# A change to a kernel

A Trainium2 kernel in Tile. Each change is traced through the code before it is run; then its result is given, and at the end why.

## The inputs

From the reference program:

~~~python
D_MODEL = 1024
BATCH = 1
SEQ = 2048
DEPTH = 1
CHUNK = 64
D_MIX = D_MODEL
N_MIXERS = 4
GROUP_W = D_MIX // N_MIXERS
S5_CH = 16
S5_G = GROUP_W // S5_CH
S5_P = 64
RW_HD = 64
RW_H = GROUP_W // RW_HD
RW_W_LORA = 64
RW_A_LORA = 64
RW_G_LORA = 128
RW_IN = 3 * GROUP_W + RW_W_LORA + RW_A_LORA + RW_G_LORA
RW_GN_EPS = 64e-5
SB_HD = 64
SB_H = GROUP_W // SB_HD
SB_QBLOCK = 128
ML_HD = 64
ML_H = GROUP_W // ML_HD
ML_CONV = 4
D_FF = 2816
FFN_CONV = 3
LN_EPS = 1e-5
DN_ALPHA = (2 * DEPTH) ** 0.25
DN_BETA = (8 * DEPTH) ** -0.25
IN_SIZES = (GROUP_W, RW_IN, GROUP_W, GROUP_W, GROUP_W, GROUP_W, GROUP_W, GROUP_W, GROUP_W, ML_H, ML_H)
N_IN = sum(IN_SIZES)
RW_SIZES = (GROUP_W, GROUP_W, GROUP_W, RW_W_LORA, RW_A_LORA, RW_G_LORA)
kernel_name = 'hybrid_s5_rwkv7_stickbreak_mlstm_convffn'
_first_inputs = setup_inputs
_narrow_inputs = setup_inputs
~~~

The reference program's inputs, by name, type and shape:

~~~text
x: float32 [1, 2048, 1024]
ln_in_g: float32 [1024]
ln_in_b: float32 [1024]
w_in: float32 [1, 1024, 3080]
s5_lambda_re: float32 [1, 16, 64]
s5_lambda_im: float32 [1, 16, 64]
s5_log_dt: float32 [1, 16]
s5_b_re: float32 [1, 16, 64, 16]
s5_b_im: float32 [1, 16, 64, 16]
s5_c_re: float32 [1, 16, 16, 64]
s5_c_im: float32 [1, 16, 16, 64]
s5_d: float32 [1, 256]
s5_w_glu: float32 [1, 256, 256]
s5_b_glu: float32 [1, 256]
rw_mu: float32 [1, 1024]
rw_w0: float32 [1, 256]
rw_w2: float32 [1, 64, 256]
rw_a0: float32 [1, 256]
rw_a2: float32 [1, 64, 256]
rw_g2: float32 [1, 128, 256]
rw_k_k: float32 [1, 256]
rw_k_a: float32 [1, 256]
rw_r_k: float32 [1, 4, 64]
rw_ln_g: float32 [1, 256]
rw_ln_b: float32 [1, 256]
ml_conv_w: float32 [1, 4, 512]
ml_conv_b: float32 [1, 512]
ml_b_i: float32 [1, 4]
ml_b_f: float32 [1, 4]
ml_ln_g: float32 [1, 256]
w_out: float32 [1, 1024, 1024]
ln1_g: float32 [1, 1024]
ln1_b: float32 [1, 1024]
ffn_w_up: float32 [1, 1024, 5632]
ffn_conv_w: float32 [1, 3, 2816]
ffn_conv_b: float32 [1, 2816]
ffn_w_down: float32 [1, 2816, 1024]
ln2_g: float32 [1, 1024]
ln2_b: float32 [1, 1024]
~~~

## The kernel

This version passes the check below. Parts that the changes do not touch are left out, as marked.

~~~python
import math
from contextlib import ExitStack, nullcontext
import concourse.bass as bass
import concourse.tile as tile
from concourse import mybir
from concourse.masks import make_identity
from concourse._compat import with_exitstack
F32 = mybir.dt.float32
F32R = mybir.dt.float32r
AF = mybir.ActivationFunctionType
ALU = mybir.AluOpType
AX = mybir.AxisListType
PSUM = bass.MemoryType.PSUM
# ... lines 14 to 16 left out
TB = 512
# ... lines 18 to 32 left out
def r32(ap):
    return ap.bitcast(F32)
class K:
    def __init__(self, ctx, tc, a, seq):
# ... lines 37 to 40 left out
        self.const = ctx.enter_context(tc.tile_pool(name="const", bufs=1))
        self.dram = ctx.enter_context(tc.tile_pool(name="dram", bufs=1, space=DRAM))
        self.ps = ctx.enter_context(tc.tile_pool(name="ps", bufs=1, space=PSUM))
# ... lines 44 to 47 left out
    def load_ffn_conv(self):
        nc, a = self.nc, self.a
        self.ffn_cw = self.const.tile([128, NFF, 3], F32, name="ffn_cw")
        for j in range(3):
            FCQ(nc).dma_start(self.ffn_cw[:, :, j], a["ffn_conv_w"][0, j].rearrange("(f p) -> p f", p=128))
        self.ffn_cb = self.const.tile([128, NFF], F32, name="ffn_cb")
        FCQ(nc).dma_start(self.ffn_cb, a["ffn_conv_b"][0].rearrange("(f p) -> p f", p=128))
    def psum(self, tag, bufs, name=None, shape=None):
        if tag == "mm":
            self.mmi += 1
            tag, bufs = f"m{self.mmi % self.mmn}", 1
        return self.ps.tile(shape or [128, 512], F32, tag=tag, bufs=bufs, name=name or tag)
    def rsqrt(self, pool, out, var, eps):
# ... lines 61 to 63 left out
        nc.gpsimd.tensor_scalar(t, var, eps, None, op0=ALU.add)
        nc.gpsimd.tensor_tensor(out, t, self.mhalf.to_broadcast([128, n]), op=ALU.pow)
    def layer_norm(self, pool, out, src, g, b, tmp, e1=None, e2=None):
        nc = self.nc
        st = pool.tile([128, 2, 6], F32, tag="ln_st", name="ln_st")
# ... lines 69 to 78 left out
        (e2 or nc.gpsimd).tensor_tensor(out, tmp, b, op=ALU.add)
# ... lines 80 to 83 left out
    def split(self, hi, lo, src, eng="act"):
        nc = self.nc
        if eng == "act":
            nc.scalar.copy(hi, src)
        else:
            nc.vector.tensor_copy(hi, src)
        nc.vector.tensor_tensor(lo, src, r32(hi), op=ALU.subtract)
    def transposed_split(self, src_tiles, hi, lo, tag="a", ks=range(KD)):
        nc = self.nc
        for k in ks:
            p = self.psum(tag, 2, name="tp_ps")
            for t, s in enumerate(src_tiles):
                nc.tensor.transpose(p[:, t * 128:(t + 1) * 128], s[:, k * 128:(k + 1) * 128], self.ident)
            self.split(hi[:, k, :], lo[:, k, :], p)
def load_w(K_, pool, src, c0, n, tag, bufs, rows=D, eng="act", dma=None,
# ... lines 99 to 104 left out
    for o in range(0, n, step):
        for k in range(0, kt, ks):
            cs, kk = slice(o, o + step), slice(k, k + ks)
            raw = (rawpool or pool).tile([128, ks, step], F32, tag=rtag or tag + "r", bufs=rbufs or bufs, name="wraw")
            (dma or nc.sync).dma_start(raw, src.rearrange("(k p) n -> p k n", p=128)[:, kk, c0 + o:c0 + o + step])
            if eng == "act":
                nc.scalar.copy(hi[:, kk, cs], raw)
            else:
                (nc.gpsimd if eng == "pool" else nc.vector).tensor_copy(hi[:, kk, cs], raw)
            (lo_eng or nc.vector).tensor_tensor(lo[:, kk, cs], raw, r32(hi[:, kk, cs]), op=ALU.subtract)
    return hi, lo
def mm3(nc, ps, pairs, start=True, **kw):
    n = len(pairs)
    for i, (lh, ll, rh, rl) in enumerate(pairs):
        nc.tensor.matmul(ps, lh, rh, start=start and i == 0, stop=False, **kw)
        nc.tensor.matmul(ps, lh, rl, start=False, stop=False, **kw)
        nc.tensor.matmul(ps, ll, rh, start=False, stop=i == n - 1, **kw)
def load_wo(K_, st):
    c = st.enter_context(K_.tc.tile_pool(name="oc", bufs=1, reuse_waits="tile", side="right"))
    ws = [load_w(K_, c, K_.a["w_out"][0], i * 512, 512, f"wo{i}", 1, rtag="y", rbufs=3, piece=128)
          for i in range(2)]
    def load_y(ti):
        y = c.tile([128, KD, 128], F32R, tag="y", bufs=3, name="y")
        K_.nc.sync.dma_start(r32(y), K_.yT_d.rearrange("(k p) t -> p k t", p=128)[:, :, ti * 128:ti * 128 + 128])
        yh = c.tile([128, KD, 128], F32R, tag="yh", bufs=2, name="yh")
        K_.split(yh, y, r32(y))
        return y, yh
    return ws, load_y, load_y(0)
def phase_o(K_, wo):
    tc, nc, a = K_.tc, K_.nc, K_.a
    ws, load_y, ny = wo
    nt = 4 * K_.ntb
    with tc.tile_pool(name="ow", bufs=2, reuse_waits="tile") as w:
        def load(ti):
            h = w.tile([128, D], F32, tag="h", bufs=4, name="h")
            nc.sync.dma_start(h, a["x"][0, ti * 128:ti * 128 + 128, :])
            return h
# ... lines 142 to 160 stand in the diff
            G(T[7], r[:, 1], r[:, 0], op=ALU.subtract)
            G(T[4], q[:, 1], T[6], op=ALU.subtract)
            for i, t in ((5, T[5]), (7, T[7]), (3, r[:, 1]), (6, T[6]), (4, T[4])):
                put(i, t)
        nxt, last = load(0), None
        gi = K_.bcast_row(w, a["ln_in_g"], D, "ln_in_g", OBQ)
        bi = K_.bcast_row(w, a["ln_in_b"], D, "ln_in_b", OBQ)
        nc.scalar.mul(gi, gi, ALPHA)
        nc.scalar.mul(bi, bi, ALPHA)
        for ti in range(nt):
            t0 = ti * 128
            y, yh = ny
            h, nxt = nxt, load(ti + 1) if ti + 1 < nt else None
            if ti + 1 < nt:
                ny = load_y(ti + 1)
            if ti == 0:
                g = K_.bcast_row(w, a["ln1_g"][0], D, "ln1_g", OBQ)
                b = K_.bcast_row(w, a["ln1_b"][0], D, "ln1_b", OBQ)
            nc.scalar.activation(h, h, AF.Identity, scale=K_.lnst[:, ti, 1:2], bias=K_.lnst[:, ti, 0:1])
            nc.gpsimd.tensor_tensor(h, h, gi, op=ALU.mult)
            nc.vector.tensor_tensor(h, h, bi, op=ALU.add)
            for d in range(2):
                p = K_.psum("mm", 3)
                mm3(nc, p, [(yh[:, k, :], y[:, k, :], ws[d][0][:, k, :], ws[d][1][:, k, :]) for k in range(KD)])
                ds = slice(d * 512, (d + 1) * 512)
                nc.vector.tensor_tensor(h[:, ds], h[:, ds], p, op=ALU.add)
            if last:
                channels(*last)
            K_.layer_norm(w, h, h, g, b, h, e2=OE2(nc, ti))
            nc.sync.dma_start(K_.h1_d[t0:t0 + 128, :], h)
            last = (ti, h)
        channels(*last)
def proj_cm(K_, wt, hT, ps):
    mm3(K_.nc, ps, [(wt[0][:, k, :], wt[1][:, k, :], hT[k][0], hT[k][1]) for k in range(KD)])
def proj_tm(K_, wt, hT, ps, i):
    ts = slice(i * 128, (i + 1) * 128)
    mm3(K_.nc, ps, [(hT[k][0][:, ts], hT[k][1][:, ts], wt[0][:, k, :], wt[1][:, k, :]) for k in range(KD)])
def mlstm_conv(K_, w, ps, halo, wts, bias):
# ... lines 199 to 202 left out
    nc.scalar.activation(cv, ps, AF.Identity, bias=bias, scale=wts[:, h:h + 1])
    for d in range(h - 1, -1, -1):
        o, wd = h - d, wts[:, d:d + 1]
        STT(cv[:, o:], ps[:, 0:TB - o], wd, cv[:, o:], op0=ALU.mult, op1=ALU.add)
        STT(cv[:, 0:o], halo[:, d:], wd, cv[:, 0:o], op0=ALU.mult, op1=ALU.add)
    nc.vector.tensor_copy(halo, ps[:, TB - h:])
    return cv
def phase_p(K_, st, st5):
# ... lines 211 to 213 left out
    c = st.enter_context(tc.tile_pool(name="pc", bufs=1, reuse_waits="tile", side="right"))
    w = st.enter_context(tc.tile_pool(name="pw", bufs=2, reuse_waits="tile", side="right"))
    if True:
# ... lines 217 to 220 left out
        def layer_in(tb):
            xs = []
            for i in range(4):
                ti = tb * 4 + i
                x = w.tile([128, D], F32, tag="x", bufs=4, name="x")
                nc.sync.dma_start(x, a["x"][0, ti * 128:ti * 128 + 128, :])
# ... lines 227 to 231 left out
                rs, nm = K_.lnst[:, ti, 1:2], K_.lnst[:, ti, 0:1]
                K_.rsqrt(w, rs, mv[:, 1:2], LN_EPS)
                STT(nm, mv[:, 0:1], -1.0, rs, op0=ALU.mult, op1=ALU.mult)
                TS(x, x, mv[:, 0:1], rs, op0=ALU.subtract, op1=ALU.mult)
# ... lines 236 to 238 left out
            for k in range(KD):
# ... lines 240 to 243 left out
                TS(u, p, g[:, k:k + 1], b[:, k:k + 1], op0=ALU.mult, op1=ALU.add)
                nc.scalar.copy(hi[:, k, :], u)
                last = (nc.gpsimd if k % 2 else nc.vector).tensor_tensor(lo[:, k, :], u, r32(hi[:, k, :]),
                                                                         op=ALU.subtract)
            K_.hold = last.ins
            nc.sync.dma_start(K_.hT_d[tb, 0], r32(hi))
            nc.sync.dma_start(K_.hT_d[tb, 1], r32(lo))
# ... lines 251 to 256 left out
        TS(omu, mu, -1.0, 1.0, op0=ALU.mult, op1=ALU.add)
# ... lines 258 to 262 left out
        EV = lambda bufs=4, dt=F32: w.tile([128, TB], dt, tag="ev", bufs=bufs, name="ev")
        for tb in range(K_.ntb):
            tcs = slice(tb * TB, (tb + 1) * TB)
            def cm(c0):
                wt = load_w(K_, w, w_in, c0, 128, "wc", PWB, rawpool=w, rtag="raw", rbufs=PRB, lo_eng=nc.gpsimd, dma=PWQ(nc))
# ... lines 268 to 270 left out
            def mixed(s):
# ... lines 272 to 274 left out
                STT(t[:, 1:], p[:, 0:TB - 1], mu[:, s:s + 1], t[:, 1:], op0=ALU.mult, op1=ALU.add)
                STT(t[:, 0:1], rhalo[:, s:s + 1], mu[:, s:s + 1], t[:, 0:1], op0=ALU.mult, op1=ALU.add)
                nc.vector.tensor_copy(rhalo[:, s:s + 1], p[:, TB - 1:])
                return t
            for hf in range(2):
                p = cm(OFF_S5 + hf * 128)
                zp = EV()
                nc.scalar.copy(zp.rearrange("p (j n) -> p j n", j=S5J), p.rearrange("p (n j) -> p j n", j=S5J))
# ... lines 283 to 285 left out
            for hp in range(2):
                ps_ = slice(hp * 128, (hp + 1) * 128)
                for q, (rows, bias) in enumerate(((slice(0, 64), w0), (slice(64, 128), a0))):
# ... lines 289 to 293 left out
            if tb == 0:
                K_.s5 = s5_setup(K_, st5.enter_context(tc.tile_pool(name="5c", bufs=1, reuse_waits="tile")))
# ... lines 296 to 304 left out
            yield
def phase_q(K_, st):
# ... lines 307 to 309 left out
    c = st.enter_context(tc.tile_pool(name="qc", bufs=1, reuse_waits="tile", side="right"))
    w = st.enter_context(tc.tile_pool(name="qw", bufs=2, reuse_waits="tile", side="right"))
# ... lines 312 to 322 left out
    EV = lambda bufs=3, dt=F32: w.tile([128, TB], dt, tag="ev", bufs=bufs, name="ev")
    for tb in range(K_.ntb):
        tcs = slice(tb * TB, (tb + 1) * TB)
        hT = []
        for q in range(4):
            hq = [w.tile([128, 2, TB], F32R, tag=f"hT{i}", bufs=4, name=f"hT{i}") for i in range(2)]
            for i in range(2):
                HTQ(nc).dma_start(r32(hq[i]), K_.hT_d[tb, i][:, 2 * q:2 * q + 2, :])
            hT += [(hq[0][:, k, :], hq[1][:, k, :]) for k in range(2)]
        def cm(c0):
            wt = load_w(K_, w, w_in, c0, 128, "wc", 2, rawpool=w, rtag="raw", rbufs=QRB, kpiece=4, eng=QENG, lo_eng=nc.gpsimd)
# ... lines 334 to 336 left out
        for i in range(4):
# ... lines 338 to 342 left out
            yield
        for i in range(2):
# ... lines 345 to 347 left out
            yield
# ... lines 349 to 353 left out
        yield
        for c0, dst in ((OFF_MLV, K_.xv_d), (OFF_SBV, K_.sv_d)):
            for hf in range(2):
                t = EV()
                nc.scalar.copy(t, cm(c0 + hf * 128))
# ... lines 359 to 363 left out
                nc.scalar.copy(v[:, :, 0:64], p.rearrange("p (n d) -> p n d", d=64))
# ... lines 365 to 368 left out
                yield
        for q, off in enumerate((OFF_SBK, OFF_SBQ)):
            for hp in range(2):
                p = cm(off + hp * 128)
                kh, kl = EV(dt=F32R), EV(dt=F32R)
                if q:
                    nc.scalar.mul(kh, p, 0.125)
                    STT(kl, p, 0.125, r32(kh), op0=ALU.mult, op1=ALU.subtract)
                else:
                    K_.split(kh, kl, p)
                nc.sync.dma_start(K_.sk_d[q, 0, hp, :, tcs], r32(kh))
                nc.sync.dma_start(K_.sk_d[q, 1, hp, :, tcs], r32(kl))
                yield
def phase_s(K_, st):
    tc, nc, a = K_.tc, K_.nc, K_.a
    nkb = K_.seq // 128
    c = st.enter_context(tc.tile_pool(name="sc", bufs=1, reuse_waits="tile"))
    w = st.enter_context(tc.tile_pool(name="sw", bufs=2, reuse_waits="tile"))
# ... lines 387 to 401 left out
    def scores(u, q):
        n, i = u["n"], u["i"]
        ns, lg = slice(TB - n, TB), K_.psum("a", 2)
# ... lines 405 to 407 left out
        nc.tensor.matmul(lgn, q[1], kt, start=False, stop=not u["first"])
        if u["first"]:
# ... lines 410 to 415 left out
        back = slice(TB, TB - n - 1 if n < TB else None, -1)
        p = u["prev"]
        nc.vector.tensor_tensor_scan(af[:, back], r[:, back], zero.to_broadcast([128, n + 1]),
                                     p["af"][:, TB - p["n"]:TB - p["n"] + 1] if p else 1.0, op0=ALU.mult, op1=ALU.add)
        (nc.gpsimd if i % 4 in WPP else nc.vector).tensor_tensor(be[:, ns], be[:, ns], af[:, TB - n + 1:], op=ALU.mult)
        u.update(be=be, af=af)
    def flip(u):
# ... lines 423 to 427 left out
        if i % 4 in EVA:
            nc.scalar.copy(wt[:, 0:n], p[:, 0:n])
# ... lines 430 to 432 left out
    def values(u):
        nonlocal last
# ... lines 435 to 439 left out
        with tc.issue_after(last) if last is not None else nullcontext():
            for j in range(nb):
                kb = u["k0"] // 128 + j
                m = nc.tensor.matmul(o, v[:, kb, h * 64:h * 64 + 64], u["wt"][:, j * 128:(j + 1) * 128],
                                     start=u["first"] and j == 0, stop=u["k0"] == 0 and j == nb - 1,
                                     skip_group_check=True)
        last = m.ins
        if u["k0"] == 0 and e == 1 and u["t"] % 4 == 3:
            y = w.tile([128, TB], F32, tag="y", name="y")
            nc.scalar.copy(y, g["av"])
            nc.sync.dma_start(K_.yT_d[512 + g["hp"] * 128:512 + g["hp"] * 128 + 128, g["cs"]], y)
    def step(i):
        if 0 <= i - TLAG < len(units):
            flip(units[i - TLAG])
        j = i - TLAG - VLAG
        if 0 <= j < len(units) and j % 2:
            for e in range(2):
                values(units[j - 1 + e])
    units = []
    for tb in range(K_.ntb):
        cs = slice(tb * TB, (tb + 1) * TB)
        sk = lambda q, y: K_.sk_d[q, y].rearrange("a (e p) t -> p (a e) t", p=64)[:, :, cs]
        dh, dl = (w.tile([128, 4, TB], F32R, tag=n, bufs=1, name=n) for n in ("qdh", "qdl"))
        for y in range(2):
            o = slice(y * 64, y * 64 + 64)
            nc.sync.dma_start(r32(kst[o, :, cs]), sk(0, y))
            nc.sync.dma_start(r32(dh[o]), sk(1, 0))
            nc.sync.dma_start(r32(dl[o]), sk(1, 1))
        nc.sync.dma_start(v[:, tb * 4:tb * 4 + 4, :], K_.sv_d.rearrange("(b p) n -> p b n", p=128)[:, tb * 4:tb * 4 + 4, :])
        for hp in range(2):
            g = dict(hp=hp, cs=cs)
            for t in range(tb * 4, tb * 4 + 4):
                prev = [None, None]
                for kc in range(tb, -1, -1):
                    for e in range(2):
                        h, first = hp * 2 + e, kc == tb
                        u = dict(g=g, t=t, e=e, h=h, k0=kc * TB, n=(t % 4 + 1) * 128 if first else TB, first=first,
                                 i=len(units), prev=prev[e])
                        prev[e] = u
                        units.append(u)
                        qs = slice(t % 4 * 128, t % 4 * 128 + 128)
                        scores(u, (dh[:, h, qs], dl[:, h, qs]))
                        step(u["i"])
                        yield u["n"] / TB
    n = len(units)
    for i in range(n, n + TLAG + VLAG):
        step(i)
        yield 1
def head_norm_tm(K_, w, h, nh, eps, tag, sq=None):
# ... lines 489 to 491 left out
    nc.vector.tensor_reduce(mu, h, axis=AX.X, op=ALU.add)
    nc.vector.tensor_scalar(mu, mu, 1.0 / 64, None, op0=ALU.mult)
    yield
    nc.vector.tensor_tensor(h, h, bc(mu), op=ALU.subtract)
# ... lines 496 to 505 left out
def phase_x(K_, st):
    tc, nc, a = K_.tc, K_.nc, K_.a
    L, NCH = 128, TB // 128
    c = st.enter_context(tc.tile_pool(name="xc", bufs=1, reuse_waits="tile", side="right"))
    w = st.enter_context(tc.tile_pool(name="xw", bufs=2, reuse_waits="tile", side="right"))
# ... lines 511 to 541 left out
    for tb in range(K_.ntb):
        cs = slice(tb * TB, (tb + 1) * TB)
# ... lines 544 to 567 left out
    def loads(tb):
        cs = slice(tb * TB, (tb + 1) * TB)
# ... lines 570 to 597 left out
    def store(tb, hn, hp):
        cs = slice(tb * TB, (tb + 1) * TB)
# ... lines 600 to 609 left out
    for tb in range(K_.ntb):
# ... lines 611 to 639 left out
        for c0 in range(0, NCH, 2):
            pc = K_.psum("mm", 3)
# ... lines 642 to 646 left out
            for i in range(c0, c0 + 2):
                new = []
# ... lines 649 to 693 left out
RC = 64
NRC = TB // RC
RW_C = math.exp(-0.5)
def phase_r(K_, st):
    tc, nc, a = K_.tc, K_.nc, K_.a
    TT, TS, STT = nc.vector.tensor_tensor, nc.vector.tensor_scalar, nc.vector.scalar_tensor_tensor
    c = st.enter_context(tc.tile_pool(name="rc", bufs=1, reuse_waits="tile"))
    w = st.enter_context(tc.tile_pool(name="rw", bufs=2, reuse_waits="tile"))
    col = lambda name, n: c.tile([128, n], F32, name=name)
    H = (slice(0, 64), slice(64, 128))
# ... lines 704 to 780 left out
    def zin(tb, s, tag, bufs=1):
# ... lines 782 to 784 left out
    T = lambda tag, bufs=1: w.tile([128, TB], F32, tag=tag, bufs=bufs, name=tag)
    def pre(tb, hp, u):
# ... lines 787 to 796 left out
        nc.gpsimd.tensor_tensor(rn, rn, K_.mhalf.to_broadcast([128, 8]), op=ALU.pow)
# ... lines 798 to 822 left out
        pb = K_.psum(PRET, 1 if PRET == "m2" else 2)
        nc.tensor.matmul(pb, rkb[:, hp, :], k2, start=True, stop=True)
        bo = T("bo", 3)
        TT(bo, vz, pb, op=ALU.mult)
        u.update(kn=kn, rz=rz, vz=vz, W=W, we=we, BK=BK, bo=bo)
        yield
    def front(tb, hp, u):
# ... lines 830 to 836 left out
        for q in range(2):
            ps = [K_.psum("a", 2) for _ in range(2)]
# ... lines 839 to 893 left out
        u.update(AR=AR, GB=GB, AL=AL, TWm=TWm, sv=sv)
        yield
    def back(tb, hp, u):
        AR, GB, AL, we, bo, sv = (u[n] for n in ("AR", "GB", "AL", "we", "bo", "sv"))
        ps_ = slice(hp * 128, (hp + 1) * 128)
# ... lines 899 to 902 left out
        def prod(lhsT, rhs):
            p = K_.psum("b", 2)
            for cc in range(NRC):
                for e in range(2):
                    nc.tensor.matmul(p[H[e], cc * RC:(cc + 1) * RC], lhsT[H[e], cc], rhs[H[e], cc],
# ... lines 908 to 910 left out
        for i in range(2):
# ... lines 912 to 914 left out
            nc.scalar.copy(flat(Y), p)
            if i == 0:
                p = prod(Y, Wm)
                wn = t64("W32")
                TT(flat(wn), flat(Wm), p, op=ALU.subtract)
            p = prod(Wm, Y)
            tn = t64(("T32", "T64")[i])
            TT(flat(tn), flat(Tm), p, op=ALU.subtract)
            Tm, Wm = tn, wn
            yield
        Z = w.tile([128, NRC, 128], F32, tag="Z", bufs=1, name="Z")
        for q in range(2):
            p = K_.psum("b", 2)
            for i in range(4):
                for e in range(2):
                    nc.tensor.matmul(p[H[e], i * 128:(i + 1) * 128], Tm[H[e], q * 4 + i],
                                     GB[H[e], q * 4 + i, 1:3, :].rearrange("p y l -> p (y l)"), start=True, stop=True)
            nc.scalar.copy(Z[:, q * 4:q * 4 + 4].rearrange("p c m -> p (c m)"), p)
        yield
        PQ = [w.tile([128, NRC, 128], F32, tag=f"PQ{e}", bufs=1, name=f"PQ{e}") for e in range(2)]
        for q in range(2):
            ps = [K_.psum("b", 2) for _ in range(2)]
            for i in range(4):
                for e in range(2):
                    nc.tensor.matmul(ps[e][:, i * 128:(i + 1) * 128], AL[H[e], q * 4 + i], Z[H[e], q * 4 + i],
                                     start=True, stop=True)
            for e in range(2):
                TT(PQ[e][:, q * 4:q * 4 + 4], AR[e][:, q * 4:q * 4 + 4, 1:3, :].rearrange("p c y l -> p c (y l)"),
                   ps[e].rearrange("p (c m) -> p c m", m=128), op=ALU.subtract)
        yield
        hn = w.tile([128, NRC, RC], F32, tag="hn", bufs=1, name="hn")
        HC = NRC // 2
        for cc in range(NRC):
            if cc % HC == 0:
                pc = K_.psum("c", 1)
                py = [pc[:, e * HC * RC:(e + 1) * HC * RC] for e in range(2)]
            cs = slice(cc % HC * RC, (cc % HC + 1) * RC)
            for e in range(2):
                nc.tensor.matmul(py[e][:, cs], PQ[e][:, cc], sv[e][:, cc], start=True, stop=True)
                if tb + 1 < K_.ntb or cc + 1 < NRC:
                    nxt = sv[e][H[e], (cc + 1) % NRC]
                    wc = we[H[e], cc:cc + 1]
                    if e:
                        nc.scalar.activation(nxt, py[e][H[e], cs], AF.Identity, scale=wc)
                    else:
                        TS(nxt, py[e][H[e], cs], wc, None, op0=ALU.mult)
                if cc % HC == HC - 1:
                    nc.scalar.copy(flat(hn[H[1 - e], cc + 1 - HC:cc + 1]), py[e][H[1 - e], :])
        yield
# ... lines 964 to 966 left out
        for cc in range(NRC):
            for e in range(2):
                nc.tensor.matmul(p[H[e], cc * RC:(cc + 1) * RC], hn[H[1 - e], cc], idh[1 - e], start=True, stop=True)
        y = T("y")
        nc.scalar.activation(y, p, AF.Identity, scale=c1(lng), bias=c1(lnb))
        TT(y, y, bo, op=ALU.add)
# ... lines 973 to 976 left out
        yield
    us = [(tb, hp, {}) for tb in range(K_.ntb) for hp in range(2)]
    yield from pre(*us[0])
    for i, u in enumerate(us):
        if i + 1 < len(us):
            yield from pre(*us[i + 1])
        yield from front(*u)
        if i:
            yield from back(*us[i - 1])
    yield from back(*us[-1])
# ... lines 987 to 996 left out
def s5_setup(K_, c):
    tc, nc, a = K_.tc, K_.nc, K_.a
    TT, TS, STT = nc.vector.tensor_tensor, nc.vector.tensor_scalar, nc.vector.scalar_tensor_tensor
    if True:
        EA = c.tile([128, 8, 2, 128], F32, name="s5_EA")
        CR = c.tile([128, 8, 5, 32], F32, name="s5_CR")
        CI = c.tile([128, 8, 5, 32], F32, name="s5_CI")
        MT = c.tile([128, 8, 128], F32, name="s5_MT")
        cs = c.tile([128, 8, S5N], F32, name="s5_cos")
        sn = c.tile([128, 8, S5N], F32, name="s5_sin")
        rho = c.tile([128, 8], F32, name="s5_rho")
        with tc.tile_pool(name="5s", bufs=1, reuse_waits="tile") as s:
# ... lines 1009 to 1022 left out
            for i, n in enumerate(("c_re", "c_im")):
# ... lines 1024 to 1034 left out
            TS(k, th, 1.0 / (2.0 * math.pi), big, op0=ALU.mult, op1=ALU.add)
            TS(k, k, big, None, op0=ALU.subtract)
            nc.vector.tensor_copy(r, th)
            for v in _two_pi_parts():
                STT(r, k, -v, r, op0=ALU.mult, op1=ALU.add)
# ... lines 1040 to 1044 left out
            TS(r, r, math.pi / 2, None, op0=ALU.add)
# ... lines 1046 to 1049 left out
            t1, t2, zr, zi, rd = st("t1"), st("t2"), st("zr"), st("zi"), st("rd")
            TT(t1, lr, lr, op=ALU.mult)
            TT(t2, li, li, op=ALU.mult)
            TT(rd, t1, t2, op=ALU.add)
            nc.vector.reciprocal(rd, rd)
            am = st("am")
            TS(am, ar, 1.0, None, op0=ALU.subtract)
            TT(t1, am, lr, op=ALU.mult)
            TT(t2, ai, li, op=ALU.mult)
            TT(t1, t1, t2, op=ALU.add)
            TT(zr, t1, rd, op=ALU.mult)
            TT(t1, ai, lr, op=ALU.mult)
            TT(t2, am, li, op=ALU.mult)
            TT(t1, t1, t2, op=ALU.subtract)
            TT(zi, t1, rd, op=ALU.mult)
            gr, gi = st("gr", (128, 8, 4, 32)), st("gi", (128, 8, 4, 32))
            u1, u2 = st("u1", (128, 8, 32)), st("u2", (128, 8, 32))
# ... lines 1067 to 1070 left out
            def cmul(orr, oi, xr, xi, yr, yi, w1, w2):
                TT(w1, xr, yr, op=ALU.mult)
                TT(w2, xi, yi, op=ALU.mult)
                TT(w1, w1, w2, op=ALU.subtract)
                TT(w2, xr, yi, op=ALU.mult)
                TT(oi, xi, yr, op=ALU.mult)
                TT(oi, oi, w2, op=ALU.add)
                nc.vector.tensor_copy(orr, w1)
            v1, v2 = u1[:, :, 0:16], u2[:, :, 0:16]
            xr, xi = st("xr", (128, 8, 16)), st("xi", (128, 8, 16))
            cmul(xr, xi, br, bi, bc(zr, 16), bc(zi, 16), v1, v2)
            for e in range(2):
                es = slice(e * 64, e * 64 + 64)
                nc.vector.tensor_copy(gr[es, :, 3, e * 16:e * 16 + 16], xr[es])
                nc.vector.tensor_copy(gi[es, :, 3, e * 16:e * 16 + 16], xi[es])
            for j in (2, 1, 0):
                cmul(gr[:, :, j], gi[:, :, j], gr[:, :, j + 1], gi[:, :, j + 1], bc(ar, 32), bc(ai, 32), u1, u2)
            for i, dst in ((0, CR), (1, CI)):
                for f in range(2):
# ... lines 1090 to 1092 left out
                    for e in range(2):
                        es = slice(e * 64, e * 64 + 64)
# ... lines 1095 to 1099 left out
            for t in range(4):
                cmul(CR[:, :, t + 1], CI[:, :, t + 1], CR[:, :, t], CI[:, :, t], bc(ar, 32), bc(na, 32), u1, u2)
            for f in range(8):
# ... lines 1103 to 1105 left out
                nc.scalar.copy(EA[:, f].rearrange("p e m -> p (e m)"), p[:, 0:256])
            for q in range(2):
                p = K_.psum("b", 2)
                for f in range(4):
                    g = q * 4 + f
                    for j in range(S5J):
                        o = p[j * 32:j * 32 + 32, f * 128 + j * 32:f * 128 + 128]
                        n = S5J - j
                        for i, (b_, c_) in enumerate(((gr, CR), (gi, CI))):
                            nc.tensor.matmul(o, b_[:, g, 3, :], c_[:, g, 0:n, :].rearrange("p t c -> p (t c)"),
                                             start=i == 0, stop=i == 1)
                for j in range(S5J):
                    js = slice(j * 32, j * 32 + 32)
                    nc.vector.tensor_copy(MT[js, q * 4:q * 4 + 4, j * 32:],
                                          p[js].rearrange("p (f m) -> p f m", m=128)[:, :, j * 32:])
            for f in range(8):
                STT(MT[:, f], K_.ident, dd[:, f:f + 1], MT[:, f], op0=ALU.mult, op1=ALU.add)
            TT(t1, mag, mag, op=ALU.mult)
            TT(rho, t1, t1, op=ALU.mult)
            c2, s2 = st("c2"), st("s2")
            cmul(c2, s2, co, si, co, si, t1, t2)
            cmul(cs[:, :, 0], sn[:, :, 0], c2, s2, c2, s2, t1, t2)
            w1, w2 = st("w1", (128, 8, S5N // 2)), st("w2", (128, 8, S5N // 2))
            m = 1
            while m < S5N:
                lo, hi = slice(0, m), slice(m, 2 * m)
                b8 = lambda t: t[:, :, m - 1:m].to_broadcast([128, 8, m])
                cmul(cs[:, :, hi], sn[:, :, hi], cs[:, :, lo], sn[:, :, lo], b8(cs), b8(sn), w1[:, :, lo], w2[:, :, lo])
                m *= 2
    return EA, CR, CI, MT, cs, sn, rho
def s5_main(K_, st):
    tc, nc, a = K_.tc, K_.nc, K_.a
    TT = nc.vector.tensor_tensor
    EA, CR, CI, MT, cs, sn, rho = K_.s5
    w = st.enter_context(tc.tile_pool(name="5w", bufs=1, reuse_waits="tile"))
# ... lines 1141 to 1150 left out
    def states(tb, q):
# ... lines 1152 to 1158 left out
        fs = slice(q * 4, q * 4 + 4)
# ... lines 1160 to 1166 left out
        C, S = cs[:, fs], sn[:, fs]
        T = lambda n: w.tile([128, 4, S5N], F32, tag=n, bufs=1, name=n)
        rr, ri, x1, x2 = T("rr"), T("ri"), T("x1"), T("x2")
        TT(rr, C, v3(pe[0]), op=ALU.mult)
        TT(x1, S, v3(pe[1]), op=ALU.mult)
        TT(rr, rr, x1, op=ALU.add)
        TT(ri, C, v3(pe[1]), op=ALU.mult)
        TT(x2, S, v3(pe[0]), op=ALU.mult)
        TT(ri, ri, x2, op=ALU.subtract)
        for i, t in ((0, rr), (1, ri)):
            for f in range(4):
                g = q * 4 + f
                nc.vector.tensor_tensor_scan(t[:, f, :], rho[:, g:g + 1].to_broadcast([128, S5N]), t[:, f, :],
                                             Sx[i][:, g, 0:1], op0=ALU.mult, op1=ALU.add)
        TT(x1, C, rr, op=ALU.mult)
        TT(x2, S, ri, op=ALU.mult)
        TT(Sx[0][:, fs, 1:], x1, x2, op=ALU.subtract)
        TT(x1, S, rr, op=ALU.mult)
        TT(x2, C, ri, op=ALU.mult)
        TT(Sx[1][:, fs, 1:], x1, x2, op=ALU.add)
# ... lines 1187 to 1212 left out
            p = K_.psum("mm", 3)
            for k in range(2):
                nc.tensor.matmul(p, wgl[:, k, hf * 128:hf * 128 + 128], yc[:, k, :], start=k == 0, stop=k == 1)
            sg = w.tile([128, TB], F32, tag="sg", name="sg")
            nc.scalar.activation(sg, p, AF.Sigmoid, bias=bgl[:, hf:hf + 1])
            so = w.tile([128, TB], F32, tag="so", name="so")
            TT(so.rearrange("p (n j) -> p j n", j=S5J), jn(sg), jn(yc[:, hf, :]), op=ALU.mult)
            nc.sync.dma_start(K_.yT_d[hf * 128:hf * 128 + 128, tb * TB:(tb + 1) * TB], so)
    units = [(tb, q) for tb in range(K_.ntb) for q in range(2)]
    for i in range(len(units) + 3):
        if i < len(units):
            states(*units[i])
        if 0 <= i - 1 < len(units):
            outputs(*units[i - 1])
        if i >= 4 and i % 2 == 0:
            glu(i // 2 - 2)
        yield
# ... lines 1230 to 1350 stand in the diff
    w_dn = a["ffn_w_down"][0].rearrange("(j e p) (d c) -> j e p d c", e=2, p=128, d=2)
    banks = [0]
    def bank():
        t = ("m0", "a", "b", "m1", "a", "b", "m2", "c")[banks[0] % 8]
        banks[0] += 1
        return K_.psum(t, 2 if t in "ab" else 1)
    with tc.tile_pool(name="db", bufs=DBB, reuse_waits="tile") as wb, tc.tile_pool(name="da", bufs=2, reuse_waits="tile") as wa, \
            tc.tile_pool(name="dc", bufs=1, reuse_waits="tile") as c, tc.tile_pool(name="dw", bufs=2, reuse_waits="tile") as w:
        def load_b(i):
            ts = []
            for j in range(NFP):
                l = wb.tile([128, 512], F32R, tag="dbl", name="dbl")
                h = wb.tile([128, 512], F32R, tag="dbh", name="dbh")
                if i in (1, 2, 3):
                    src = w_dn[j, i > 1][:, i == 3, :]
                    r = wb.tile([128, 512], F32, tag="dbr", bufs=3, name="dbr")
                else:
                    src = K_.wt_d[{5: 0, 6: 1, 7: 2, 4: 3}[i], :, j, :]
                    r = r32(l)
# ... lines 1370 to 1373 left out
        def load_a(i, fb, ch):
            l = wa.tile([128, NFP, 256], F32R, tag="dal", name="dal")
            h = wa.tile([128, NFP, 256], F32R, tag="dah", name="dah")
            nc.sync.dma_start(r32(l), K_.ad_d[i - 1, fb, ch])
            K_.split(h, l, r32(l))
            return h, l
        def finish(ti, t):
            t0 = ti * 128
            h = w.tile([128, D], F32, tag="hres", bufs=3, name="hres")
            nc.sync.dma_start(h, K_.h1_d[t0:t0 + 128, :])
            STT(t, h, ALPHA, t, op0=ALU.mult, op1=ALU.add)
            K_.layer_norm(w, t, t, g2, b2, t, e2=nc.vector if FL2(ti) else None)
            nc.sync.dma_start(out[0, t0:t0 + 128, :], t)
        Bn = load_b(DNO[0])
        An = load_a(DNO[0], 0, 0)
        accs = [[c.tile([128, D], F32, name=f"acc{e}{n}") for n in range(8)] for e in range(2)]
        steps = [(i, fb, ch) for i in DNO for fb in range(2) for ch in range(2)]
        g2 = K_.bcast_row(c, a["ln2_g"][0], D, "ln2_g")
        b2 = K_.bcast_row(c, a["ln2_b"][0], D, "ln2_b")
        for s, (i, fb, ch) in enumerate(steps):
            if s % 4 == 0:
                B = Bn
            ah, al = An
            if s + 1 < len(steps):
                An = load_a(*steps[s + 1])
            if s % 4 == 1 and s + 3 < len(steps):
                Bn = load_b(steps[s + 3][0])
            for t in range(2):
                n = fb * 4 + ch * 2 + t
                ts = slice(t * 128, t * 128 + 128)
                p = bank()
                mm3(nc, p, [(ah[:, j, ts], al[:, j, ts], *B[j]) for j in range(NFP)])
                x, y = accs[0][n], accs[1][n]
                x0, x1, y0, y1 = x[:, 0:512], x[:, 512:], y[:, 0:512], y[:, 512:]
                if i == 1:
                    nc.scalar.copy(x0, p)
# ... lines 1410 to 1420 stand in the diff
    dr = lambda name, *sh: k.dram.tile(list(sh), F32, name=name)
    k.z5_d = dr("z5_d", k.ntb, 2, 128, S5J, S5N)
    k.y5_d = dr("y5_d", k.ntb, 128, 8, S5N)
    k.hT_d = dr("hT_d", k.ntb, 2, 128, KD, TB)
    k.rz_d = dr("rz_d", k.ntb, 11, 128, TB)
    k.sk_d = dr("sk_d", 2, 2, 2, 128, seq)
    k.sv_d = dr("sv_d", seq, 256)
    k.xq_d = dr("xq_d", 4, 128, seq)
    k.xv_d = dr("xv_d", seq, 260)
    k.xo_d = dr("xo_d", 2, 128, seq)
    k.lnst = k.const.tile([128, seq // 128, 2], F32, name="lnst")
# ... lines 1432 to 1437 stand in the diff
    none = iter(())
    def ahead(g, n):
        while True:
            with tc.high_priority(n) if n else nullcontext():
                v = next(g, None)
            if v is None and g.gi_frame is None:
                return
            yield v or 1
    left, right = ExitStack(), ExitStack()
    s5 = none
    if "P" in parts:
        for tb, _ in enumerate(phase_p(k, right, left)):
            if tb == 0:
                s5 = ahead(s5_main(k, left), S5HP)
            for _ in range(S5_IN_P[tb]):
                next(s5, None)
        right.close()
    q = phase_q(k, right) if "Q" in parts else none
    nq = 15 * k.ntb if "Q" in parts else 0
    def qstep(n=1):
        nonlocal nq
        for _ in range(n):
            next(q, None)
            nq -= 1
    k.mmn = 2 if PRET == "m2" else 3
# ... lines 1463 to 1467 left out
    for i, _ in enumerate(r):
# ... lines 1469 to 1472 left out
    s = ahead(phase_s(k, left), SHP) if "S" in parts else none
    for _ in range(max(nq, 0)):
        qstep()
        for _ in range(SQ):
            next(s, None)
    for _ in q:
        pass
    right.close()
    x = ahead(phase_x(k, right), XHP) if "X" in parts else none
    acc, wo = XLEAD, []
    for n in s:
        acc += n * XRATE
        while acc >= 1 and not wo:
            acc -= 1
            if next(x, None) is None:
                right.close()
                wo = load_wo(k, right) if "O" in parts else [0]
    for _ in x:
        pass
    if not wo:
        right.close()
# ... lines 1494 to 1500 stand in the diff
    phase_d(k, out)
# ... lines 1502 to 1508 stand in the diff
SY, GQ, AQ = (lambda nc: nc.sync), (lambda nc: nc.gpsimd), (lambda nc: nc.scalar)
RHP, SHP, XHP, S5HP = 0, 0, 0, 30
FCQ, P1Q, P2Q = SY, SY, AQ
PWB, PRB, PWQ = 3, 3, SY
HTQ, ZQ, YQ, CQ = SY, SY, SY, SY
QRB, QENG = 2, "act"
WPP, EVA, TLAG, VLAG, SRB, SEB = (0, 1, 2), (0, 2), 4, 3, 4, 6
XST, XKE, XVP = (1, 3), "A", 0
XRATE, XLEAD = 0.7, 4
_INS = ["x", "ln_in_g", "ln_in_b", "w_in", "s5_lambda_re", "s5_lambda_im", "s5_log_dt", "s5_b_re", "s5_b_im",
        "s5_c_re", "s5_c_im", "s5_d", "s5_w_glu", "s5_b_glu", "rw_mu", "rw_w0", "rw_w2", "rw_a0", "rw_a2", "rw_g2",
        "rw_k_k", "rw_k_a", "rw_r_k", "rw_ln_g", "rw_ln_b", "ml_conv_w", "ml_conv_b", "ml_b_i", "ml_b_f", "ml_ln_g",
        "w_out", "ln1_g", "ln1_b", "ffn_w_up", "ffn_conv_w", "ffn_conv_b", "ffn_w_down", "ln2_g", "ln2_b"]
SEQ = 2048
def kernel(**inputs):
    import numpy as np
    import concourse.bacc as bacc
# ... lines 1526 to 1537 left out
~~~

## The check

Each version is built for the chip and then run in the instruction-level simulator with its race detector on. The run must end, and the outputs must be finite and agree with the reference within bounds. A version can fail by a data race, a semaphore race, a deadlock, NaN or inf, wrong values, a read of memory that it has not written, or a refusal by the build. The simulator fills memory that was never written with NaN and refuses most reads of bytes that still belong to an earlier tile. Tile gives a tile its slot at its first write; tiles of one tag take their slots in the order in which the code first writes them, while other ready work may be reordered; a deadlock over slots is found when the kernel is built.

## Change 1, to the kernel above

~~~diff
--- before.py
+++ after.py
@@ -142,19 +142,20 @@
         hrs = {}
         V, G = nc.vector.tensor_tensor, nc.gpsimd.tensor_tensor
         def channels(ti, h):
-            r = hrs[ti] = w.tile([128, 2, 4, 128], F32, tag="hr", bufs=5, name="hr")
+            r = hrs[ti] = w.tile([128, 2, 4, 128], F32, tag="hr", bufs=3, name="hr")
             for kh in range(2):
                 p = K_.psum("a", 2)
                 for k in range(4):
                     ks = slice((kh * 4 + k) * 128, (kh * 4 + k + 1) * 128)
                     nc.tensor.transpose(p[:, k * 128:(k + 1) * 128], h[:, ks], K_.ident)
                 nc.scalar.copy(r[:, kh].rearrange("p k t -> p (k t)"), p)
-            put = lambda i, t: nc.sync.dma_start(K_.bm_d[i - 1, ti // 8, :, :, ti % 4 * 128:ti % 4 * 128 + 128], t)
-            if ti % 8 < 4:
+            m = ti % 8 // 2 * 128
+            put = lambda i, t: nc.sync.dma_start(K_.bm_d[i - 1, ti // 8, :, :, m:m + 128], t)
+            if ti % 2 == 0:
                 put(1, r[:, 0])
                 put(2, r[:, 1])
                 return
-            q = hrs[ti - 4]
+            q = hrs[ti - 1]
             T = {i: w.tile([128, 4, 128], F32, tag="T", bufs=3, name="T") for i in (5, 6, 7, 4)}
             V(T[5], r[:, 0], q[:, 0], op=ALU.subtract)
             V(T[6], r[:, 1], T[5], op=ALU.subtract)
@@ -1230,121 +1231,174 @@
 DFF = 2816
 NFF = DFF // 128
 NFP = NFF // 2
-UPO, DNO = (1, 6, 2, 7, 5, 4, 3), (1, 6, 2, 7, 5, 3, 4)
-def first_moving(K_, pool):
-    T = lambda n: pool.tile([128, 4, 512], F32R, name=n)
-    raw = lambda: pool.tile([128, 4, 512], F32, tag="braw", bufs=2, name="braw")
-    return {i: (T(f"bh{i}"), T(f"bl{i}")) for i in (1, 6, 2)}, raw
+DNO = (1, 6, 2, 7, 5, 3, 4)
+def first_tiles(K_, pool):
+    B = {i: tuple(pool.tile([128, 4, 512], F32R, name=f"b{n}{i}") for n in "hl") for i in (1, 2)}
+    def raw(i):
+        return pool.tile([128, 4, 128], F32, tag=f"wr{i}", bufs=2 if i in (4, 7, 3) else 1, name=f"wr{i}")
+    return B, raw, lambda n, i: pool.tile([128, 4, 128], F32R, tag=f"w{n}{i}", name=f"w{n}{i}")
+def pairs(t, e):
+    return t.rearrange("p (n e c) -> p n e c", e=2, c=128)[:, :, e, :]
+def tiles4(t):
+    return t.rearrange("p (n c) -> p n c", c=128)
 def phase_u(K_, early):
     tc, nc, a = K_.tc, K_.nc, K_.a
-    Bs, braw = early
-    V, G = nc.vector.tensor_tensor, nc.gpsimd.tensor_tensor
+    Bs, raw, early_w = early
+    V = nc.vector.tensor_tensor
     STT = nc.vector.scalar_tensor_tensor
     w_up = a["ffn_w_up"][0].rearrange("(h k p) n -> h p k n", h=2, p=128)
     w_dn = a["ffn_w_down"][0].rearrange("(j e p) (d c) -> j e p d c", e=2, p=128, d=2)
-    banks = [0]
-    def bank():
-        t = ("m0", "a", "b", "m1", "a", "b", "m2", "c")[banks[0] % 8]
-        banks[0] += 1
-        return K_.psum(t, 2 if t in "ab" else 1)
-    with tc.tile_pool(name="ub", bufs=1, reuse_waits="tile") as wb, tc.tile_pool(name="uw", bufs=1, reuse_waits="tile") as ww, \
-            tc.tile_pool(name="uc", bufs=2, reuse_waits="tile", side="right") as w:
-        for i in (7, 5, 4, 3):
-            Bs[i] = tuple(wb.tile([128, 4, 512], F32R, name=f"b{n}{i}") for n in "hl")
+    units = [(fb, f) for fb in range(2) for f in range(NFF)]
+    N = len(units)
+    psb = lambda tags, n, bufs=1: K_.ps.tile([128, 512], F32, tag=tags[n % len(tags)],
+                                             bufs=2 if tags[n % len(tags)] in "ab" else 1, name="u_ps")
+    with tc.tile_pool(name="uw", bufs=1, reuse_waits="tile", side="right") as ww, \
+            tc.tile_pool(name="uc", bufs=2, reuse_waits="tile") as w:
+        for i in (6, 5, 7, 4, 3):
+            Bs[i] = tuple(ww.tile([128, 4, 512], F32R, name=f"b{n}{i}") for n in "hl")
+        late_w = lambda n, i: ww.tile([128, 4, 128], F32R, tag=f"w{n}{i}", name=f"w{n}{i}")
         cw, cb = K_.ffn_cw, K_.ffn_cb
         halo = w.tile([128, NFF, 2], F32, bufs=1, name="ffn_halo")
         nc.vector.memset(halo, 0.0)
-        def moving(fb):
-            for i in UPO:
-                h, l = Bs[i]
-                r = braw() if i in BRAW else r32(l)
-                nc.sync.dma_start(r, K_.bm_d[i - 1, fb])
-                nc.scalar.copy(h, r)
-                (V if i in BDV else G)(l, r, r32(h), op=ALU.subtract)
-        def weights(f):
-            L, H = ({i: ww.tile([128, 4, 128], F32R, tag=f"w{n}{i}", name=f"w{n}{i}") for i in range(1, 8)} for n in "lh")
-            r11, r12, r21, r22, s1, s2 = (ww.tile([128, 4, 128], F32, tag=f"wr{q}", name=f"wr{q}") for q in range(6))
+        raws, ws, st = {}, {}, {}
+        def moving(i, fb):
+            h, l = Bs[i]
+            nc.sync.dma_start(r32(l), K_.bm_d[i - 1, fb])
+            for q in range(2):
+                qs = slice(2 * q, 2 * q + 2)
+                nc.scalar.copy(h[:, qs], r32(l[:, qs]))
+                V(l[:, qs], r32(l[:, qs]), r32(h[:, qs]), op=ALU.subtract)
+        def fetch(n):
+            fb, f = units[n]
             us, gs = slice(f * 128, f * 128 + 128), slice(DFF + f * 128, DFF + f * 128 + 128)
-            for t, kh, cs in ((r11, 0, us), (r21, 0, gs), (r22, 1, gs), (r12, 1, us)):
-                nc.sync.dma_start(t, w_up[kh][:, :, cs])
-            G(s1, r21, r22, op=ALU.add)
-            G(s2, s1, r11, op=ALU.subtract)
-            G(r21, r11, r21, op=ALU.subtract)
-            l = {1: r11, 6: s2, 2: r12, 7: r21, 5: s1, 4: r22, 3: r12}
-            for i in UPO:
-                if i == 3:
-                    G(r12, r12, s2, op=ALU.subtract)
-                nc.scalar.copy(H[i], l[i])
-                (V if i in UDV else G)(L[i], l[i], r32(H[i]), op=ALU.subtract)
-            return {i: (H[i], L[i]) for i in L}
+            r = raws[n] = {i: raw(i) for i in (1, 2, 4, 7, 6, 5, 3)}
+            for i, kh, cs in ((1, 0, us), (4, 1, gs), (2, 1, us)) + (((7, 0, gs),) if fb == 0 else ()):
+                nc.sync.dma_start(r[i], w_up[kh][:, :, cs])
+            if fb:
+                for q, i in enumerate((6, 5, 7, 3)):
+                    nc.sync.dma_start(r[i], K_.su_d[f, q])
+        def sums(n):
+            r = raws[n]
+            V(r[5], r[7], r[4], op=ALU.add)
+            V(r[6], r[5], r[1], op=ALU.subtract)
+            V(r[7], r[1], r[7], op=ALU.subtract)
+            V(r[3], r[2], r[6], op=ALU.subtract)
+        def keep_sums(n):
+            for q, i in enumerate((6, 5, 7, 3)):
+                nc.sync.dma_start(K_.su_d[units[n][1], q], raws[n][i])
+        def weight(n, i):
+            if n >= N:
+                return
+            new = early_w if i in (1, 2, 6, 5) else late_w
+            h, l = ws[n, i] = new("h", i), new("l", i)
+            r = raws[n][i]
+            nc.scalar.copy(h, r)
+            V(l, r, r32(h), op=ALU.subtract)
+        def product(n, i, p, start):
+            (wh, wl), (bh, bl) = ws.pop((n, i)), Bs[i]
+            mm3(nc, p, [(wh[:, k, :], wl[:, k, :], bh[:, k, :], bl[:, k, :]) for k in range(4)], start,
+                skip_group_check=True)
+            weight(n + 1, i)
+            if n == NFF - 1:
+                moving(i, 1)
         def down_sums(j):
+            t = w.tile([128, 8, 256], F32, tag="wds", bufs=1, name="wds")
             for c in range(0, 512, 256):
-                t = w.tile([128, 8, 256], F32, tag="S", bufs=1, name="wds")
+                if c:
+                    t = w.tile([128, 8, 256], F32, tag="wds", bufs=1, name="wds")
                 for e in range(2):
                     nc.sync.dma_start(t[:, 2 * e:2 * e + 2], w_dn[j, e][:, :, c:c + 256])
                 b11, b12, b21, b22 = (t[:, n] for n in range(4))
                 t1, t2, t3, t4 = (t[:, 4 + n] for n in range(4))
-                G(t1, b12, b11, op=ALU.subtract)
-                G(t2, b22, t1, op=ALU.subtract)
-                G(t3, b22, b12, op=ALU.subtract)
-                G(t4, b21, t2, op=ALU.subtract)
+                V(t1, b12, b11, op=ALU.subtract)
+                V(t2, b22, t1, op=ALU.subtract)
+                V(t3, b22, b12, op=ALU.subtract)
+                V(t4, b21, t2, op=ALU.subtract)
                 nc.sync.dma_start(K_.wt_d[:, :, j, c:c + 256].rearrange("t p c -> p t c"), t[:, 4:8])
-        units = [(fb, f) for fb in range(2) for f in range(NFF)]
-        acts = []
-        wn = weights(0)
-        for n, (fb, f) in enumerate(units):
-            if f == 0:
-                moving(fb)
-            ws = wn
-            u = w.tile([128, 2 + 1024], F32, tag="u", name="u")
-            g = w.tile([128, 1024], F32, tag="g", name="g")
-            u0, u1, g0, g1 = u[:, 2:514], u[:, 514:], g[:, 0:512], g[:, 512:]
-            nc.gpsimd.tensor_copy(u[:, 0:2], halo[:, f, :])
-            pa, pb, pc = bank(), bank(), bank()
-            def product(i, p, start):
-                (wh, wl), (bh, bl) = ws[i], Bs[i]
-                mm3(nc, p, [(wh[:, k, :], wl[:, k, :], bh[:, k, :], bl[:, k, :]) for k in range(4)], start,
-                    skip_group_check=True)
-            product(1, pa, True)
-            nc.scalar.copy(g0, pa)
-            product(6, pb, True)
-            V(u1, g0, pb, op=ALU.add)
-            product(2, pa, False)
-            nc.scalar.copy(u0, pa)
-            if n + 1 < len(units):
-                wn = weights(units[n + 1][1])
-            product(7, pb, False)
-            V(g1, g0, pb, op=ALU.add)
-            product(5, pc, True)
-            V(g1, g1, pc, op=ALU.add)
-            product(4, pb, False)
-            V(g0, g0, pb, op=ALU.add)
-            product(3, pc, False)
-            V(u1, u1, pc, op=ALU.add)
+                yield
+        acts, stores = [], []
+        ds = iter(())
+        def activate(n):
+            nonlocal acts
+            fb, f = units[n]
+            u, g = st[n]["u"], st[n]["g"]
             cv = w.tile([128, 1024], F32, tag="cv", name="cv")
             nc.scalar.activation(cv, u[:, 2:], AF.Identity, bias=cb[:, f:f + 1], scale=cw[:, f, 2:3])
             for d in (1, 0):
                 STT(cv, u[:, d:d + 1024], cw[:, f, d:d + 1], cv, op0=ALU.mult, op1=ALU.add)
             if fb == 0:
-                nc.gpsimd.tensor_copy(halo[:, f, :], u[:, 1024:])
+                nc.scalar.copy(halo[:, f, :], u[:, 1024:])
             nc.scalar.activation(cv, cv, AF.Gelu_apprx_tanh)
             V(cv, cv, g, op=ALU.mult)
             acts.append(cv)
             if f % 2:
                 x, y = acts
                 acts, j = [], f // 2
-                a11, a21, a12, a22 = x[:, 0:512], x[:, 512:], y[:, 0:512], y[:, 512:]
+                a11, a21, a12, a22 = pairs(x, 0), pairs(x, 1), pairs(y, 0), pairs(y, 1)
                 S = w.tile([128, 4, 512], F32, tag="S", bufs=1, name="S")
-                s1, s2, s3, s4 = (S[:, q] for q in range(4))
+                s1, s2, s3, s4 = (tiles4(S[:, q]) for q in range(4))
                 V(s1, a21, a22, op=ALU.add)
                 V(s2, s1, a11, op=ALU.subtract)
                 V(s3, a11, a21, op=ALU.subtract)
                 V(s4, a12, s2, op=ALU.subtract)
                 for i, t in ((1, a11), (2, a12), (4, a22), (5, s1), (6, s2), (7, s3), (3, s4)):
-                    nc.sync.dma_start(K_.ad_d[i - 1, fb, :, :, j, :].rearrange("c p t -> p c t"),
-                                      t.rearrange("p (c t) -> p c t", c=2))
-                if fb == 0:
-                    down_sums(j)
+                    for c in range(2):
+                        nc.sync.dma_start(K_.ad_d[i - 1, fb, c, :, j, :].rearrange("p (n c) -> p n c", c=128), t[:, 2 * c:2 * c + 2, :])
+        for i in (1, 2):
+            moving(i, 0)
+        fetch(0)
+        sums(0)
+        for i in (1, 2, 6, 5, 7, 4, 3):
+            weight(0, i)
+            if i in (6, 5, 7, 4, 3):
+                moving(i, 0)
+        keep_sums(0)
+        fetch(1)
+        for n in range(N + 1):
+            new, old = n < N, n > 0
+            if new:
+                fb, f = units[n]
+                u = w.tile([128, 2 + 1024], F32, tag="u", bufs=3, name="u")
+                g = w.tile([128, 1024], F32, tag="g", name="g")
+                st[n] = dict(u=u, g=g)
+                q = st[n]
+                u0, u1, g0, g1 = pairs(u[:, 2:], 0), pairs(u[:, 2:], 1), pairs(g, 0), pairs(g, 1)
+                nc.scalar.copy(u[:, 0:2], halo[:, f, :])
+                pb, pc = psb(("a", "a", "b"), n), psb(("m0", "m1"), n)
+                q.update(u1=u1, g0=g0, pb=pb, pc=pc)
+                pa = psb(("m2", "c"), n)
+                product(n, 1, pb, True)
+                nc.scalar.copy(u0, tiles4(pb))
+                product(n, 2, pa, True)
+                V(u0, u0, tiles4(pa), op=ALU.add)
+                if n + 1 < N and units[n + 1][0] == 0:
+                    sums(n + 1)
+            if old:
+                o = st[n - 1]
+                product(n - 1, 4, o["pb"], False)
+                nc.scalar.copy(o["g0"], tiles4(o["pb"]))
+            if new:
+                product(n, 6, pb, False)
+                nc.scalar.copy(u1, tiles4(pb))
+                product(n, 5, pc, True)
+            if old:
+                product(n - 1, 3, o["pc"], False)
+                V(o["u1"], o["u1"], tiles4(o["pc"]), op=ALU.add)
+            if new:
+                product(n, 7, pb, False)
+                nc.scalar.copy(g1, tiles4(pb))
+                V(g1, g1, tiles4(pc), op=ALU.add)
+                if n + 1 < N and units[n + 1][0] == 0:
+                    keep_sums(n + 1)
+                if n + 2 < N:
+                    fetch(n + 2)
+            if old:
+                activate(n - 1)
+                if units[n - 1][0]:
+                    if units[n - 1][1] % 2 == 0:
+                        ds = down_sums(units[n - 1][1] // 2)
+                    next(ds, None)
+                del st[n - 1]
 def phase_d(K_, out):
     tc, nc, a = K_.tc, K_.nc, K_.a
     V, STT = nc.vector.tensor_tensor, nc.vector.scalar_tensor_tensor
@@ -1410,11 +1464,11 @@
                 for o, q in {6: ((x1, x0),), 2: ((x0, x0),), 7: ((y0, x1),), 5: ((y1, y0), (x1, x1)), 3: ((x1, x1),),
                              4: ((y0, y0),)}.get(i, ()):
                     V(o, q, p, op=ALU.add)
-                ti = fb * 8 + ch * 2 + t
+                ti = fb * 8 + (ch * 2 + t) * 2
                 if i == 3:
                     finish(ti, x)
                 if i == 4:
-                    finish(ti + 4, y)
+                    finish(ti + 1, y)
 @with_exitstack
 def kern(ctx: ExitStack, tc: tile.TileContext, a: dict, out: bass.AP, seq: int, parts="PQRXSOF"):
     k = K(ctx, tc, a, seq)
@@ -1432,6 +1486,7 @@
     k.gt_d = dr("gt_d", 8, seq)
     k.yT_d = a["yT"] if "yT" in a else k.dram.tile([D, seq], F32, name="yT_d")
     k.h1_d = a["h1"] if "h1" in a else k.dram.tile([seq, D], F32, name="h1_d")
+    k.su_d = dr("su_d", NFF, 4, 128, 4, 128)
     k.bm_d = dr("bm_d", 7, 2, 128, 4, 512)
     k.ad_d = dr("ad_d", 7, 2, 2, 128, NFP, 256)
     k.wt_d = dr("wt_d", 4, 128, NFP, 512)
@@ -1494,7 +1549,7 @@
         wo = load_wo(k, right) if "O" in parts else [0]
     left.close()
     with tc.tile_pool(name="fe", bufs=1, reuse_waits="tile") as early:
-        first = first_moving(k, early)
+        first = first_tiles(k, early)
         phase_o(k, wo)
         right.close()
         phase_u(k, first)
@@ -1502,7 +1557,7 @@
 OBQ, OE2 = (lambda nc: nc.sync), (lambda nc, t: None)
 FL2 = lambda t: t % 2 == 1
 FCB = 3
-UDV, BRAW, BDV, DBB = (1, 6, 2, 5), (1, 6, 7, 4), (1, 6, 7, 4), 17
+DBB = 17
 QSTEP = 5
 S5_IN_P, S5Q, QLEFT, SQ = (1, 2, 2, 2), 1, 8, 2
 PRET = "a"
~~~

### Trace

1. Hunks in order.
 - `channels`: tag `hr` goes from 5 to 3 bufs, the column becomes `m = ti % 8 // 2 * 128`, and the partner tile is `hrs[ti - 1]` instead of `hrs[ti - 4]`.
 - `first_tiles`: the early pool `fe` holds B tiles 1 and 2, the raw weight tags `wr1..7`, and the split weights 1, 2, 6, 5.
 - `phase_u`: a pipeline in which products 4 and 3 of unit n-1 run inside trip n. `u` goes to 3 bufs, `wds` is a new tag and `raws` a dict of the raw tiles; PSUM comes from `psb`; sums are kept in `su_d`; pools change sides; `down_sums` becomes a generator run in fb 1.
 - `phase_d`: row tiles become `fb*8 + (ch*2+t)*2` and that plus 1.
 - `su_d` is added; UDV, BRAW and BDV are dropped.

2. Row pairing. For ti=0, m=0 and puts 1 and 2 write block 0. For ti=1, m=0, q is tile 0, and puts 5, 7, 3, 6, 4 write block 0. For ti=6 and 7, m=384. For ti=15, fb=1 and m=384. All seven planes of `bm_d` are filled for four blocks in each fb. Block n holds tiles 2n and 2n+1. With B11=q0, B21=q1, B12=r0, B22=r1, the formulas are unchanged.

3. Does `hr` with 3 bufs block? Tile ti+3 needs a slot that one of the three tiles before it has freed. The last reader of an even tile is `channels(ti+1)`, and that of an odd tile is its own call. Both come earlier in the code, so it closes. Tag `T` has four tiles on three slots. T[4] needs a slot that T[5] or T[7] frees, and their puts stand later in the code, but each put depends only on its own tile and sits on the sync queue, while T[4] is written by GpSimd. No cycle forms, and neither the count nor the lines changed.

4. Raw slots. At trip n, `fetch(n + 2)` comes last among the uses of the raw tiles.
 - `wr1`, `wr2` (1 slot): readers of unit n+1 are `weight(n+1, 1/2)`, called inside `product(n, 1/2)`, and `sums(n+1)`. Both are above the fetch.
 - `wr6`, `wr5` (1 slot): `weight(n+1, 6/5)` and `keep_sums(n+1)` are above too.
 - `wr4`, `wr3` (2 slots): unit n+2 needs unit n's slot. `weight(n, 4/3)` comes from `product(n-1, 4/3)` in trip n, above the fetch. When `sums(n+1)` writes r[3] it needs unit n-1's slot, read in trip n-1.
 - `wr7` (2 slots): its readers are above.
 Start: `fetch(0)`, `sums(0)`, seven weights, `keep_sums(0)`, `fetch(1)`; all unit 0 readers with single slots precede their reuse.

5. Who writes r[6], r[5], r[7], r[3] before `weight` reads them? In fb 0, `sums(n+1)` runs before `product(n, 6)`, and `weight(n+1, 7)` comes later still. `weight(n+1, 1)` and `weight(n+1, 2)` run before `sums`, but `sums` does not write r[1] or r[2]. In fb 1 unit 22 is fetched in trip 20 from `su_d[0]`, stored by `keep_sums(0)`. Unit 43 is fetched in trip 41 from `su_d[21]`, stored in trip 20. The orders `(6, 5, 7, 3)` agree. Plane 7 from w_up is skipped exactly when `su_d` supplies it. A DRAM read after a write needs the first DMA's completion semaphore by the Trainium skill's DMA page; `su_d` is a tile of the DRAM pool, so the tile dependency supplies that wait.

6. Split weights. Each tag has one slot. `weight(n+1, i)` follows the matmuls of `product(n, i)`, whose tiles were popped. At n=43 `weight` returns because n+1=44 is not below N. Trip 44 runs only the old half: products 43/4 and 43/3, then `activate(43)`. Every popped key was created once.

7. Moving tiles at the fb change. At n=21, `product(21, 1)` ends with `moving(1, 1)`, and `product(22, 1)` follows in trip 22. Products 21/4 and 21/3 run in trip 22 and only then reload B[4] and B[3]; `product(22, 4)` is in trip 23. Could the reload overtake a matmul? The same tile objects are rewritten, so the write-after-read dependency holds it. Within `moving`, each half copies h from l before l is overwritten at the same positions.

8. PSUM slots. pb tags are a, a, b, a, a, b; pb(n) lives until product 4 in trip n+1. Tag a has 2 slots: n=3 reuses n=0's, finished in trip 1. pc alternates m0 and m1: pc(2) needs pc(0), finished in trip 1. pa alternates m2 and c. That is eight banks in all: 2+2+1+1+1+1.

9. Do the accumulations give the old values? pb after 1 is P1, copied to u0; pa=P2 is added, so u0=P1+P2. pb after 6 is P1+P6, giving u1. After 7 it is P1+P6+P7, giving g1, and P5 from pc is added. After 4 it is P1+P6+P7+P4, giving g0. pc becomes P5+P3, added to u1, so u1=P1+P6+P5+P3. The old code gives the same four sums. Later products use `start` False on a bank no other group touches. The Trainium skill's PSUM page says a matmul without first_mm adds where the bit is set, and VectorE or ScalarE accesses leave the bits alone. Product 3 must follow the g1 read of pc: it does, one trip later. No instruction takes two PSUM inputs, and GpSimd touches none.

10. Layout of u and g. `pairs` gives column n*256+e*128+c, so e=0 is row tile 2n. That matches step 2. u columns 2..1025 remain in time order, so the convolution taps stay right. The halo is saved from `u[:, 1024:]` in `activate(f)` at trip f+1 and read in trip 22+f; for f=21 that is 22 against 43. `u` on 3 slots, `g` and `cv` on 2: g(n+2) needs g(n), whose last read is in trip n+1; cv of an even unit is stored before the cv two units later.

11. Activation stores. All seven operands are [128,4,128]; for c=0 blocks 0 and 1 go to a [128,256] row viewed as [128,2,128]. In `phase_d`, block ch*2+t lies at t*128, and its row tiles are fb*8+2*block and the next. For fb=1, ch=1, t=1 they are 14 and 15. x takes the even tile, y the odd one. Every output row is written once.

12. `down_sums`. Even f in fb 1 creates the generator and runs c=0; odd f runs c=256. The last `next` is at n=44 for f=21, so all 11 j's and both halves reach `wt_d`. Each half gets its own `wds` tile, fully loaded before the sums.

13. Space in `phase_u`, per partition.
 - fe: B 32768, raw 10 x 2048 = 20480, weights 8 x 2048 = 16384; 69632.
 - uw: 10 x 8192 + 6 x 2048 = 94208.
 - uc: u 3 x 4128 = 12384 when padded, g 8192 (2 x 4096), cv 8192, S 8192, wds 8192, halo 192; 45344.
 The total is 209184, against about 212,800 usable, leaving about 3,600 for `const`. Its printed members are ffn_cw 264, ffn_cb 88 and lnst 128, beside an identity of 512 if fp32. Other members are left out, so this total is close but not shown to overflow. The old total by the same count is 205056. In `phase_o`, fe grows 4096 (from 65536) and `hr` shrinks 8192, so that phase gets smaller.

14. Names. `nonlocal acts` follows its binding in `phase_u`; `psb`, `pairs` and `tiles4` are defined; the printed lines no longer use UDV, BRAW or BDV. `right.close()` precedes the right-side `uw`, and `uc` takes the left region above fe after `ow` ends.

15. Weighing. No step found a fault. The riskiest new access is the late `product(n - 1, 3, o["pc"], False)` with its weight and raw slots. It is closed by the two slots of `wr3` and `wr4` and the alternating `("m0", "m1")`. What remains is the narrow space total of step 13, where unseen constants decide. The forecast is a pass.

Verdict before the run: it passes the check (chance of passing: 86 in 100).

### Result

The version passed the check.

## Why change 1 passed

A near version produced NaN or inf:

~~~text
NonfiniteError: su_d_83 has 65536 nan elements, 100%
~~~

From that version to this one:

~~~diff
--- before.py
+++ after.py
@@ -1353,4 +1353,5 @@
             if i in (6, 5, 7, 4, 3):
                 moving(i, 0)
+        keep_sums(0)
         fetch(1)
         for n in range(N + 1):
~~~

The near version broke at the first sums entry. In fb 1, `fetch(n)` does not form the sums. It reads them with `nc.sync.dma_start(r[i], K_.su_d[f, q])` for tags 6, 5, 7 and 3.

The loop stores sums only through `keep_sums(n + 1)` under `units[n + 1][0] == 0`, which covers units 1 to 21. Unit 0's sums are formed before the loop by `sums(0)`, so only the prologue line `keep_sums(0)` writes `su_d[0]`. Unit 22, which is fb 1 with f = 0, reads that entry when trip 20 calls `fetch(n + 2)`.

The near version lacks exactly this line. Its message reports `su_d_83` with 65536 NaN elements, 100%. One `su_d[f, q]` slice is 128 x 4 x 128 = 65536 elements, so a whole slice was unwritten, likely `su_d[0, 0]`, the first read; the message does not print the index.

The rule comes from the task's check: memory never written holds NaN. With the line present, every f from 0 to 21 is stored before its fetch. Unit 43 reads `su_d[21]` in trip 41, and it was stored in trip 20. The planes are written and read in the same order, `(6, 5, 7, 3)`.

On a chip. No chip run of this version is shown, and a pass in the simulator leaves that open.

The trace in hindsight. The forecast was right. Step 5 decided it: "In fb 1 unit 22 is fetched in trip 20 from `su_d[0]`, stored by `keep_sums(0)`", which is the line the near version lacks. Step 15 instead ranked the late product 3 as riskiest, though the only near failure shown was in `su_d`. 

Recounted and agreeing: 8 PSUM banks, trip 22 against 43 for the halo, row tiles 14 and 15, and 69632 + 94208 + 45344 = 209184 bytes, leaving about 3,600. Step 13 left the space sum open on unprinted `const` members, and the pass settles that it fits. Step 5's ordering of the DRAM store before the load rested on Tile's dependency tracking, and the run raised no race.

To carry over. When a pipelined loop stores results in DRAM for a later pass and its body handles unit n + 1, check that the prologue stores unit 0 too. Match every index the later pass reads to a write.
